# Two-layer model: attention, gated recurrence and squared-ReLU MLPs with norms

A Trainium2 kernel in Tile, and a series of changes to it. Each change is traced through the code, then its result is given.

The kernel runs attention, a first MLP, a gated linear recurrence and a second MLP on a 512 by 1024 activation, and ends with a scaled RMS normalisation. Most fp32 operands of matrix products are split into a high and a low `F32R` half, and `three` adds high-high, high-low and low-high products in one PSUM bank. Each `Mlp` works in four quarters of `DFF`, and each quarter forms its down products, and each quarter after the first its up products, from seven block products, `P1` to `P7`, whose operands are blocks or sums of blocks. The eight chunks of `x` live in the `home` pool under the tags in `HOMES`, and all but the first of the eight `low` tiles of the MLP take over the `keep` and `w3` slots when the chunks there are no longer read. Semaphores and slots come from the framework's dependency tracking, while `manual_schedule`, `issue_after` and the `Ordered` wrappers fix the order on chosen engines.

## The inputs

The reference program's inputs, by name, type and shape:

~~~text
x: float32 [1, 512, 1024]
norm_mix: float32 [2, 1024]
norm_mlp: float32 [2, 1024]
mlp_w1: float32 [2, 1024, 4096]
mlp_w2: float32 [2, 4096, 1024]
sb_w_qkv: float32 [1, 1024, 3072]
sb_w_o: float32 [1, 1024, 1024]
rg_w_in: float32 [1, 1024, 2048]
rg_conv_w: float32 [1, 4, 1024]
rg_conv_b: float32 [1, 1024]
rg_w_a: float32 [1, 16, 64, 64]
rg_b_a: float32 [1, 1024]
rg_w_x: float32 [1, 16, 64, 64]
rg_b_x: float32 [1, 1024]
rg_lambda: float32 [1, 1024]
rg_w_o: float32 [1, 1024, 1024]
norm_final: float32 [1024]
~~~

## The kernel

This version passes the check below. Parts that the changes do not touch are left out, as marked.

~~~python
from contextlib import ExitStack, nullcontext
from itertools import chain, count, islice
import numpy as np
import concourse.bass as bass
import concourse.tile as tile
from concourse import mybir
from concourse.masks import make_identity
from concourse._compat import with_exitstack
F32 = mybir.dt.float32
BF16 = mybir.dt.bfloat16
F32R = mybir.dt.float32r
AF = mybir.ActivationFunctionType
ALU = mybir.AluOpType
PSUM = bass.MemoryType.PSUM
P = 128
S = 512
D = 1024
C = D // P
DFF = 4096
H = 16
HD = 64
EPS = 1e-6
RG_C = 8.0
SCALE = HD ** -0.5
START = [
    ("x", 0), ("q", 0), ("k", 0), ("x", 1), ("n", 0), ("x", 2), ("q", 1), ("k", 1), ("s", 0), ("x", 3),
    ("s", 1), ("x", 4), ("q", 2), ("k", 2), ("s", 2), ("x", 5), ("s", 3), ("x", 6), ("q", 3), ("k", 3),
    ("s", 4), ("x", 7), ("n", 1), ("s", 5), ("s", 6), ("s", 7), ("p", 0), ("m", 0), ("m", 1),
]
WARM = 42
AHEAD = 4
CUT = 2
PACE = 23.7
SCORE0, SCORES = 12, 19
VAL0, VALS = 35, 21
HOLD = 3
LESS = 4
SUMS = 6
BROAD = 10
LATER = 1
ORDER = """
R0 fz0 fz1 fc3 Pc2 fc4 az0 xz0 az1 N W2 r Pz0 fc5 ac3 jc3 W0 n0 xz1 b0 ac4 t0 fz2 Pz1 W1 jc4 n1 h0 X1
ac5 n2 fc6 X0 b2 l0 b1 X2 jc5 G0 t1 az2 Pc3 t2 s0 fz3 h1 ac6 z1 l1 h2 W3 l2 jz2 m0 G1 z0 fc7 n3 G2 s1 X3
R4 Pc4 b3 m1 T0 t3 s2 xc6 E0 E1 fz4 T1 fz6 h3 Pc5 az3 n4 d0 b4 jz3 m2 ac7 t4 E2 T2 jc7 d1 Pz2 n5 q0 d2
h4 az4 l3 W4 k0 fz5 q1 az6 G3 q2 z2 W5 X4 Pc6 b5 k1 fz7 g0 l4 g2 xz4 jz6 t5 g1 fo0 G4 s3 n6 Pz3 y1 h5 y0
s4 m3 az5 X5 l5 az7 xz5 u1 fo1 b6 k2 fo2 T3 W7 G5 jz7 t6 Pc7 ao0 s5 z3 m4 E3 u0 Pz4 ao1 n7 y2 W6 fo3 d3
b7 u2 i1 E5 t7 q3 Pz6 ao2 X7 i0 h6 X6 l6 i2 E4 z4 T4 xo0 jo1 h7 k3 Pz5 g4 l7 jo2 m5 d4 g3 ao3 T5 G6 z5
# ... lines 48 to 50 left out
EARLY = 5
# ... lines 52 to 68 left out
):
    nc = tc.nc
    V, A, G, PE = nc.vector, nc.scalar, nc.gpsimd, nc.tensor
    small = ctx.enter_context(tc.tile_pool(name="small", bufs=1))
    const = ctx.enter_context(tc.tile_pool(name="const", bufs=1))
    wpool = ctx.enter_context(tc.tile_pool(name="wpool", bufs=4))
    work = ctx.enter_context(tc.tile_pool(name="work", bufs=2))
    psum = ctx.enter_context(tc.tile_pool(name="psum", bufs=2, space=PSUM))
    TAGS = ("acc", "acc", "t", "t", "o", "o")
    turn = [0]
    def bank(tag=None):
        if tag is None:
            tag = TAGS[turn[0] % len(TAGS)]
            turn[0] += 1
        return psum.tile([P, S], F32, tag=tag, name=f"ps_{tag}")
    def f(ap):
        return ap.bitcast(F32)
    colt = const.tile([P, cols.shape[1]], F32, tag="colt", name="colt")
    def col(name):
        o, n = COLS[name]
        return colt[:, o : o + n]
    dense_ones = work.tile([P, S], BF16, tag="sq", name="dense_ones")
    V.memset(dense_ones[:, :P], 1.0)
    ones = const.tile([P, P], F32, tag="ones", name="ones")
    V.memset(ones, 1.0)
    ident = const.tile([P, P], F32, tag="ident", name="ident")
    make_identity(nc, ident)
    eps_t = small.tile([P, 16], F32, tag="eps", name="eps_t")[:, :1]
    V.memset(eps_t, EPS)
    xgh = const.tile([P, C, S], F32R, tag="xgh", name="xgh")
    xgl = const.tile([P, C, S], F32R, tag="xgl", name="xgl")
    bh = const.tile([P, C, S], F32R, tag="bh", name="bh")
    bl = const.tile([P, C, S], F32R, tag="bl", name="bl")
# ... lines 102 to 107 left out
    def inv_rms(ps):
        r = work.tile([P, S], F32, tag="r", name="r")
# ... lines 110 to 112 left out
    class Squares:
        def __init__(self):
            self.begun = False
        def chunk(self, c, xc, last=None, pool=None, e=V):
            if not self.begun:
                self.begun = True
                self.acc = work.tile([P, S], F32, tag="r", name="ssq")
                A.activation(self.acc, xc, AF.Square)
            else:
                sq = (pool or work).tile([P, S], F32, tag="sq", name="sq")
# ... lines 123 to 125 left out
        def inv_rms(self):
            ps = bank("z")
            PE.matmul(ps, ones, self.acc, start=True, stop=True)
            return inv_rms(ps)
        def inv_squares(self, ps):
# ... lines 131 to 136 left out
            rr = small.tile([P, 2 * n], F32, tag="rr", name="rr")
# ... lines 138 to 141 left out
    ROOM, UP_AT, V_AT = 64, 16, 48
    def half_slab(pool, tag, at=0):
        if pool is not wpool:
            return pool.tile([P, C, P], F32R, tag=tag, name=tag)
        t = pool.tile([P, C * P + ROOM], F32R, tag=tag, name=tag)
        return t[:, at : at + C * P].rearrange("p (c f) -> p c f", c=C)
    def slab_parts(src, cuts, at=0):
        raw = wpool.tile([P, C, P], F32, tag="raw", name="raw", bufs=3)
        wh = half_slab(wpool, "wh", at)
        wl = half_slab(wpool, "wl", at)
        def fetch(i, queue=nc.sync):
            k = slice(*cuts[i : i + 2])
            queue.dma_start(out=raw[:, k, :], in_=src[:, k, :])
        def part(i, high=A.copy):
            k = slice(*cuts[i : i + 2])
            if high:
# ... lines 158 to 165 left out
    def slab(src, cut=1, ks=range(C), at=0):
        raws = rawpools[next(loads) % len(rawpools)]
        raw = raws.tile([P, C, P], F32, tag="raw", name="raw", bufs=3 if raws is wpool else 1)
# ... lines 169 to 178 left out
        return wh, wl
    def three(ps, ah, al, wh, wl, start, stop):
        PE.matmul(ps, wh, ah, start=start, stop=False)
        PE.matmul(ps, wl, ah, start=False, stop=False)
        PE.matmul(ps, wh, al, start=False, stop=stop)
# ... lines 184 to 196 left out
    lams = {
        n: small.tile([P, C], F32, tag=f"lam_{n}", name=n)
# ... lines 199 to 226 left out
    NB = S // P
    PAIRS = H // 2
    half = [slice(0, HD), slice(HD, P)]
    so, early = {}, {}
    home = ctx.enter_context(tc.tile_pool(name="home", bufs=1))
    HOMES = (*(("keep", 4),) * 4, *(("w3", 3),) * 3, ("osum", 1))
    def home_tile(tag, n, name):
        return home.tile([P, S], F32, tag=tag, name=name, bufs=n)
    with ExitStack() as actx:
        hp = actx.enter_context(tc.tile_pool(name="hp", bufs=2))
        sp = actx.enter_context(tc.tile_pool(name="sp", bufs=1))
        later = sp.tile([P, S], F32, tag="later", name="later")
# ... lines 239 to 244 left out
        for i in range(2):
            both = []
            for nm in ("h", "l"):
                t = sp.tile([P, 2 * P], F32R, tag=f"last{nm}{i}", name=f"last{nm}{i}")
# ... lines 249 to 252 left out
        for i in range(3):
            sc = sp.tile([P, S + 1], F32, tag=f"scan{i}", name=f"scan{i}")
# ... lines 255 to 258 left out
        def stacked(tag, parts):
            both = []
            for j in range(2):
                t = hp.tile([P, S], F32R, tag=f"{tag}{j}", name=f"{tag}{j}")
# ... lines 263 to 266 left out
        def parted(x, tag):
            xh = hp.tile([P, S], F32R, tag=f"{tag}h", name=f"{tag}h", bufs=1)
            xl = hp.tile([P, S], F32R, tag=f"{tag}l", name=f"{tag}l", bufs=1)
# ... lines 270 to 272 left out
        def q_halves(pair, ps):
            q[pair] = stacked("q", parted(ps, "x"))
        def first_halves(pq, pk):
            qh, ql = parted(pq, "x")
            h = hp.tile([P, S], F32R, tag="th", name="th", bufs=3)
            l = hp.tile([P, S], F32R, tag="tl", name="tl", bufs=3)
# ... lines 279 to 281 left out
            for j in range(2):
                for tag, two, to in (("q", (qh, ql), q), ("kh", (h, h), kh), ("kl", (l, l), kl)):
                    t = hp.tile([P, S], F32R, tag=f"{tag}{j}", name=f"{tag}{j}")
# ... lines 285 to 287 left out
        def k_halves(pair, ps):
            ks = hp.tile([P, S], F32, tag="ks", name="ks", bufs=1)
# ... lines 290 to 293 left out
        def xg_step(ps, k, wh, wl):
            three(ps, xgh[:, k, :], xgl[:, k, :], wh[:, k, :], wl[:, k, :], k == 0, k == C - 1)
# ... lines 296 to 306 left out
        warm = bank("z")
        for _ in range(WARM):
            PE.matmul(warm[:, :P], dense_ones[:, :P], dense_ones[:, :P], start=True, stop=True)
        xcs = [home_tile(tag, n, "x0") for tag, n in HOMES]
        parts = [slab_parts(w_qk[i, 0], (0, 2, 4, 6, 8)) for i in range(2)]
        parts += [slab_parts(w_qk[i, 1], (0, 4, 8)) for i in range(2)]
        parts += [slab_parts(w_v[0, i], (0, 4, 8), V_AT) for i in range(2)]
        first = [bank(tag) for tag in ("acc", "acc", "t")]
        sums = hp.tile([P, S], F32, tag="early", name="ssq")
        odd = hp.tile([P, S], F32, tag="ks", name="odd", bufs=1)
        sqs = [sums, odd, *(sc[:, :S] for sc in scans)]
        sqs += [work.tile([P, S], F32, tag=tag, name="sq") for tag in ("sq", "sq", "r")]
        others = {getattr(mybir.EngineType, e) for e in ("Activation", "DVE", "Pool", "SP")}
        with tc.manual_schedule(engines=others):
            A.dma_start(out=colt, in_=cols)
            parts[1][2](0, A)
            A.activation(small.tile([P, 1], F32, tag="rt", name="early", bufs=2), eps_t, AF.Sqrt)
            for c in range(C):
                nc.sync.dma_start(out=xcs[c], in_=xT[:, c, :])
                if c in (0, 2, 4, 6):
                    for j in range(2 if c else 1):
                        parts[j][2](c // 2)
                if c in (1, 7):
                    parts[2][2](c // 7)
            for j in range(3, 6):
                for i in range(2):
                    parts[j][2](i)
            def first_products():
                units = [(0, k) for k in range(C)]
                for k, at in enumerate((2, 3, 5, 7)[:AHEAD]):
                    units.insert(at, (2, k))
                for j, k in units:
                    for n, (low, y) in enumerate(((0, xgh), (0, xgl), (1, xgh))):
                        for i in ((0, 1) if j == 0 else (j,)):
                            PE.matmul(
                                first[i], parts[i][low][:, k, :], y[:, k, :], start=k == n == 0,
                                stop=k == C - 1 and n == 2,
                            )
                first_halves(*first[:2])
# ... lines 346 to 359 left out
        def inverse():
# ... lines 361 to 366 left out
            rc, rp, rn = (small.tile([P, NB], F32, tag=n, name=n) for n in ("rc", "rp", "rn"))
            diag = work.tile([P, S], F32, tag="sq", name="diag")
            with tc.high_priority():
                norm["root"] = A.activation(rc, pc[:, :NB], AF.Sqrt, bias=eps_t, scale=1.0 / D)
                V.reciprocal(rc, rc)
                with tc.issue_after(norm["root"].ins):
                    A.activation(
                        small.tile([P, 1], F32, tag="rt", name="early", bufs=2), eps_t, AF.Sigmoid
# ... lines 375 to 384 left out
            r = work.tile([P, S], F32, tag="r", name="r")
# ... lines 386 to 389 left out
        def v_steps(m, tags=("acc",) * NB):
# ... lines 391 to 399 left out
            for t in range(NB):
                ts = slice(t * P, (t + 1) * P)
                ps = bank(tags[t])[:, : 2 * P]
                for k in range(C):
# ... lines 404 to 407 left out
                    if k == C - 1:
                        vt = hp.tile([P, 4, P], F32R, tag=f"v{t}", name=f"v{t}")
# ... lines 410 to 418 left out
        def so_part(c):
            wh, wl = slab(w_so[c], ks=range(EARLY))
            ps = bank("acc")
            for k in range(EARLY):
                three(ps, bh[:, k, :], bl[:, k, :], wh[:, k, :], wl[:, k, :], k == 0, k == EARLY - 1)
                if k == EARLY - 1:
                    early[c] = hp.tile([P, S], F32, tag="early", name="early")
# ... lines 426 to 434 left out
        def so_more(c, k):
            ps, wh, wl = so[c]
            three(ps, bh[:, k, :], bl[:, k, :], wh[:, k, :], wl[:, k, :], False, k == C - 1)
            yield
# ... lines 439 to 446 left out
            def __init__(self, tiles, k0):
                self.tiles = [t.rearrange("p (k f) -> p k f", f=P) for t in tiles]
                self.k0 = k0
            def __getitem__(self, at):
                k = at[1] - self.k0
                return self.tiles[k // 4][:, k % 4, :]
        def late_slab(c, k0, tags):
            raw = wpool.tile([P, C, P], F32, tag="raw", name="raw", bufs=3)
            nc.sync.dma_start(out=raw[:, k0:, :], in_=w_so[c][:, k0:, :])
            n = (C - k0 + 3) // 4
            tiles = [hp.tile([P, S], F32R, tag=t, name=t) for t in tags]
# ... lines 458 to 465 left out
        def score_steps(pair):
            for j in range(2):
                for qb in range(NB):
# ... lines 469 to 476 left out
                    wt = pool.tile([P, n], F32, tag=f"w{qb}", name=f"w{qb}", bufs=3)
# ... lines 478 to 498 left out
        lows = []
        def low():
            pair, o = lows.pop()
            V.tensor_tensor(bl[:, pair, :], o, f(bh[:, pair, :]), ALU.subtract)
        def value_steps(pair):
            po, ready, left = {}, {}, {}
            o = None
            def turn(j, kb):
                n = S - kb * P
                tr = bank("t")
                for qb in range(kb, NB):
                    PE.transpose(
                        tr[:, (qb - kb) * P : (qb - kb + 1) * P],
                        w[pair, j, qb][:, kb * P : (kb + 1) * P], ident,
                    )
                if kb < NB - 1:
                    th = hp.tile([P, S], F32R, tag="th", name="th", bufs=3)
                    tl = hp.tile([P, S], F32R, tag="tl", name="tl", bufs=3)
                    dh, dl, q0 = th[:, :n], tl[:, :n], kb * P
                    ready[j, kb] = dh, dl, q0
                else:
                    mh, ml = lasts[j]
                    dh, dl, q0 = mh[:, P:], ml[:, P:], (kb - 1) * P
                    ready[j, kb] = mh, ml, q0
                with tc.high_priority():
                    A.copy(dh, tr[:, :n])
                    left[j, kb] = V.tensor_tensor(dl, tr[:, :n], f(dh), ALU.subtract)
            def times(j, kb):
                nonlocal o
                if o is None:
                    o = home_tile("osum", 1, "osum")
                if kb == 0:
                    po[j] = bank("o")
                mh, ml, q0 = ready[j, kb]
                vt = v[pair // 2, kb][:, pair % 2 * 2 + j, :]
                PE.matmul(po[j][:, q0:], vt, mh, start=kb == 0, stop=False)
                PE.matmul(po[j][:, q0:], vt, ml, start=False, stop=kb == NB - 1)
                if kb == NB - 1:
                    tmp = hp.tile([HD, S], F32, tag="otmp", name="otmp", bufs=1)
                    A.copy(tmp, po[j][HD:, :])
                    V.tensor_tensor(o[half[j], :], po[j][:HD, :], tmp, ALU.add)
# ... lines 540 to 560 left out
        held_halves = []
        def hold_halves(*which):
            held_halves.append(which)
        def qk(pair):
# ... lines 565 to 582 left out
        LATE = AHEAD + sum(n for _, n in fill)
# ... lines 584 to 633 left out
    def add_x(c, ps):
        V.tensor_tensor(x[c], x[c], ps, ALU.add)
    def residual(srcs, gname, begun={}, ready={}):
        for c in range(C):
            add_x(c, begun[c][0] if c in begun else dense(srcs[c], bh, bl, halves=ready.get(c)))
            halves(gname, c, x[c])
    residual(w_so, "mlp0", so, so_next)
    NQ = DFF // D
    HS = S // 2
    BLOCKS = 7
    class Ordered:
        def __init__(self, e):
            self.e, self.on, self.prev = e, False, None
# ... lines 647 to 654 left out
        def turn(self, on):
            self.on, self.prev = on, None
    class Mlp:
        PRODUCTS = {
# ... lines 659 to 666 left out
        SOURCES = {"b11": (0, 0), "b12": (0, 1), "b21": (1, 0), "b22": (1, 1)}
        BANKS = "oottaazz"
        def __init__(self, ctx, layer):
            self.layer, self.sq, self.first = layer, Squares(), None
            self.V, self.A = Ordered(V), Ordered(A)
            self.mp = ctx.enter_context(tc.tile_pool(name=f"mlp{layer}", bufs=2))
            self.c = [
                self.mp.tile([P, 2, S], F32, tag=f"c{i}", name=f"c{i}", bufs=1) for i in range(4)
# ... lines 675 to 678 left out
            self.bp = self.blocks.enter_context(tc.tile_pool(name=f"blocks{layer}", bufs=2))
            self.u, self.lows, self.s3, self.slots = {}, {}, [], None
            self.s41 = self.bp.tile([P, C // 2, S], F32R, tag="s41", name="s41", bufs=1)
        def y(self, t, h):
            return self.c[t // 2 * 2 + h][:, t % 2, :]
        def bank(self):
            tag = self.BANKS[next(self.turns) % 8]
            return bank("acc" if tag == "a" else tag)
        def u_tile(self, p):
            if p:
                self.u[p] = self.u_tile(0)
            elif p not in self.u:
                self.u[p] = self.mp.tile([P, 2, 4, HS], F32, tag="u", name="u", bufs=1)
            return self.u[p]
        def square(self, t):
            self.squares = self.A.activation(t, t, AF.Square)
        def squared(self, c):
# ... lines 696 to 708 left out
        def places(self, p):
            if p not in self.a:
# ... lines 711 to 717 left out
                else:
                    self.a[p] = [
                        self.bp.tile([P, 2, BLOCKS, HS], F32R, tag=t, name=t, bufs=1)
                        for t in ("sh", "sl")
                    ]
            return self.a[p]
        def split(self, p, i, of, to):
            h, l = (t[:, i, to, :] for t in self.places(p))
            u = self.u[p][:, i, of, :]
            self.A.copy(h, u)
            self.ready = self.V.tensor_tensor(l, u, f(h), ALU.subtract)
        SUMS = (
            (2, 3, 2, ALU.subtract), (3, 0, 3, ALU.subtract), (0, 2, 0, ALU.subtract), (1, 0, 1, ALU.add),
        )
        def sums(self, p, i, of=slice(4)):
            u = self.u[p]
            for out, x, y, op in self.SUMS[of]:
                self.V.tensor_tensor(u[:, i, out, :], u[:, i, x, :], u[:, i, y, :], op)
        def xa(self, block, k):
            lo, hi = slice(0, HS), slice(HS, S)
            if block in (0, 1, 2):
# ... lines 739 to 745 left out
            return self.s41[:, k, ts], self.lows[C // 2 + k][:, ts]
        def s2(self, k):
            return (bh, bl)[k // 2][:, C - 1, k % 2 * HS : (k % 2 + 1) * HS]
        def sums_of_x(self, k):
# ... lines 750 to 755 left out
            for out, a, b, op in (
                (v[:, hi], u[:, hi], v[:, hi], ALU.subtract),
                (u[:, hi], u[:, lo], u[:, hi], ALU.subtract),
                (u[:, lo], v[:, hi], u[:, lo], ALU.subtract),
                (v[:, lo], u[:, lo], v[:, lo], ALU.add),
            ):
                self.V.tensor_tensor(out, a, b, op)
        def low(self, c):
            n = len(self.lows)
            if n == 0:
                t = self.mp.tile([P, S], F32R, tag="low", name="low", bufs=1)
            else:
                tag, bufs = HOMES[0] if n % 2 else HOMES[C // 2]
                t = home.tile([P, S], F32R, tag=tag, name="low", bufs=bufs)
            self.lows[c] = t
            return t
        def halves_of_sums(self, k):
            lo, hi = slice(0, HS), slice(HS, S)
            u, v = x[k], x[C // 2 + k]
            if k % 2 == 0:
                self.s3.append(work.tile([P, S], F32R, tag="r", name="s3"))
            s3 = self.s3[-1][:, hi if k % 2 else lo]
            low = self.low(k)
            self.A.copy(self.s2(k), u[:, lo])
            self.V.tensor_tensor(low[:, lo], u[:, lo], f(self.s2(k)), ALU.subtract)
            self.A.copy(s3, u[:, hi])
            self.V.tensor_tensor(low[:, hi], u[:, hi], f(s3), ALU.subtract)
            low = self.low(C // 2 + k)
            self.A.copy(self.s41[:, k, :], v)
            self.V.tensor_tensor(low, v, f(self.s41[:, k, :]), ALU.subtract)
        def replace(self):
            for i, t in enumerate(self.s3):
                self.A.copy(xgh[:, 2 * i : 2 * i + 2, HS:], f(t).rearrange("p (k n) -> p k n", k=2))
        def slots_of(self, p):
            if p == 0:
# ... lines 791 to 793 left out
            return [
                work.tile([P, S], F32, tag=t, name="u").rearrange("p (i n) -> p i n", i=2) for t in tags
            ]
        def split_slot(self, p, t, to):
            h, l = (a[:, :, to, :] for a in self.places(p))
            self.A.copy(h, t)
            self.V.tensor_tensor(l, t, f(h), ALU.subtract)
        def up(self, name, w, ps, new):
            block = self.PRODUCTS[name][0]
            w = [t.rearrange("p j (k n) -> p (j k) n", n=2 * P) for t in w]
# ... lines 804 to 813 left out
        FROM_DOWN = {
# ... lines 815 to 817 left out
        FROM_UP = {
# ... lines 819 to 827 left out
        def load(self, units, *ats):
            for g, tag in ats:
                t = self.bp.tile([P, 2, S], F32, tag=f"b{self.slots[g, tag]}", name=tag, bufs=1)
                nc.sync.dma_start(out=t.rearrange("p j n -> p (j n)"), in_=units[g]["src"](tag))
                units[g][tag] = t
        def from_up(self, q4):
            return self.units(
                [
# ... lines 836 to 841 left out
            )
        def from_down(self, q4):
            return self.units(
                [
# ... lines 846 to 860 left out
        def source(self, unit, name):
            b = self.PRODUCTS[name][1]
            if b == "b21":
                t = wpool.tile([P, C, P], F32, tag="raw", name="raw", bufs=3)
# ... lines 865 to 876 left out
        FAR = "P7", "P4"
        def times(self, name, g, i, w, ps, new, cols=slice(0, S)):
            block = self.PRODUCTS[name][0]
            ts = slice(i * P, (i + 1) * P)
            wh, wl = w
            for jj in range(2):
                h, l = (t[:, jj, block, ts] for t in self.a[g])
                first, last = new and g == jj == 0, g == jj == 1
                for n, (m, y) in enumerate(((h, wh), (h, wl), (l, wh))):
                    PE.matmul(
                        ps, m, y[:, jj, cols], start=first and n == 0,
                        stop=last and n == 2, skip_group_check=not new,
                    )
        def collect(self, name, i, ps, cols=slice(0, S)):
            out, less = self.PRODUCTS[name][4:]
            y = self.c[out][:, i, cols]
            t = NB * less + out // 2 * 2 + i
            scale = self.rr[:, t : t + 1]
            if (out, i) in self.begun:
                self.gained = self.V.scalar_tensor_tensor(y, ps, scale, y, ALU.mult, ALU.add)
            else:
                self.begun.add((out, i))
                A.activation(y, ps, AF.Identity, scale=scale)
        ORDERS = {
            "mid": "P1 0 P5 0 P1 1 P2 0 P5 1 P6 0 P6 1 P3 0 P3 1 P7 0 P7 1 P2 1 P4 0 P4 1",
            "last": "P1 0 P5 0 P1 1 P2 0 P5 1 P2 1 P6 0 P6 1 P3 0 P3 1 P7 0 P7 1 P4 0 P4 1",
        }
        def order(self, kind):
            order = self.ORDERS[kind].split()
            return [(name, int(g)) for name, g in zip(order[::2], order[1::2])]
        def part(self, sums, name, g, w):
            to = self.PRODUCTS[name][3]
            if to not in sums:
                sums[to] = [self.bank() for _ in range(2)]
            block, new = self.PRODUCTS[name][0], name in ("P1", "P5", "P2")
            wh, wl = w
            steps = [(low, i, j) for low in range(2) for i in range(2) for j in range(2)]
            for low, i, j in steps:
                h, l = (t[:, j, block, i * P : (i + 1) * P] for t in self.a[g])
                for m, y in ((h, wl),) if low else ((h, wh), (l, wh)):
                    PE.matmul(
                        sums[to][i], m, y[:, j, :],
                        start=new and g == j == low == 0 and m is h,
                        stop=g == low == j == 1, skip_group_check=not new,
                    )
        OPEN_AT = 36
        UP = "P1", "P5", "P6", "P3", "P7", "P2", "P4"
        STEPS = 28
        def run(self, first, between, end):
            steps = []
            for q4 in range(NQ):
                kind = "last" if self.layer and q4 == NQ - 1 else "mid"
                if q4:
                    steps += [("up", q4, p, name) for p in range(2) for name in self.UP]
                steps += [("down", q4, g, name) for name, g in self.order(kind)]
            units, ws, sums, us = {("down", 0): first}, {}, {}, {}
            def place(i):
                return (i + self.STEPS // 2) % self.STEPS
            def unit(i):
                kind, q4, g, _ = steps[i]
                return units[kind, q4][g]
            done, made = set(), {}
            FARS = [("P6", 0)]
            def add(i, ahead=1):
                if i >= len(steps) or i in done or steps[i][3] not in ("P5", "P6"):
                    return
                *what, name = steps[i]
                far = what[0] == "down" and (name, what[2]) in FARS
                if ahead > (5 if far else 2 if name == "P5" else what[0] == "up"):
                    return
                if steps.index((*what, {"P5": "P1", "P6": "P5"}[name])) in made:
                    done.add(i)
                    self.added(unit(i), name, far=far)
            def make(i):
                if i >= len(steps):
                    return
                name = steps[i][3]
                kind, q4, p, name = steps[i]
                at = 0
                if kind == "up":
                    at = self.OPEN_AT if (p, name) == (0, "P1") else UP_AT
                ws[i] = made[i] = self.operand(self.source(unit(i), name), at)
                for before, x in (("P5", "P7"), ("P6", "P4")):
                    if name == before:
                        self.added(unit(i), x)
            def prepare(i, then=None):
                if i < len(steps) and steps[i][0] == "up":
                    if steps[i][3] == "P7" or steps[i][1:] == (1, 0, "P4"):
                        return
                for n, name in ((i - 2, "P4"), (i - 1, "P7")):
                    if n in range(len(steps)) and n not in made and steps[n][3] == name and i > 2:
                        make(n)
                if i < len(steps) and steps[i][0] == "down":
                    add(i, 0)
                    if waiting and place(i) in (20, 22, 23):
                        self.split_slot(*waiting.pop(0))
                make(i)
                if then:
                    then()
                for n in range(i + 1, i + 6):
                    add(n, n - i)
            def last_sums(u, which):
                for to, a, b, how in which:
                    self.V.tensor_tensor(u[to], u[a], u[b], how)
            def load(i):
# ... lines 982 to 995 left out
                elif at == 22 and q4 < NQ - 1:
                    units["up", q4 + 1] = self.from_up(q4 + 1)
                    self.load(units["up", q4 + 1], (0, "b11"), (0, "b12"), (0, "b22"), (1, "b11"))
                elif at == 25 and q4 < NQ - 1:
                    self.load(units["up", q4 + 1], (1, "b12"), (1, "b22"))
            def prepare_or_hold(i, then=None):
                if i + 1 < len(steps) and steps[i + 1][0] == "up" and steps[i + 1][3] == "P1":
                    held.append(i + 4)
                else:
                    prepare(i + 4, then)
            def leave(i):
                if i < 0:
                    return
                kind, q4, p, name = steps[i]
                bank = sums[kind, q4, p if kind == "up" else 0][self.PRODUCTS[name][3]]
                if kind == "down":
                    ahead = q4 == 0 and place(i) == 25
                    if ahead:
                        prepare_or_hold(i, lambda: self.halves_of_sums(3))
                    if p:
                        for n in range(2):
                            self.collect(name, n, bank[n])
                    if not ahead:
                        prepare_or_hold(i)
                    if q4 == 0:
                        k = {19: 2, 20: 2, 24: 3}.get(place(i))
                        if k:
                            (self.sums_of_x if place(i) in (19, 24) else self.halves_of_sums)(k)
                        if place(i) == 26:
                            self.replace()
                    return
                u, three = us[p], bank.rearrange("p (i n) -> p i n", i=2)
                keep = {"P1": 0, "P6": 1, "P5": 2, "P7": 3}.get(name)
                if keep is not None:
                    self.A.copy(u[keep], three)
                if held:
                    prepare(held.pop())
                    if p:
                        self.sums(0, slice(0, 2), slice(1, 4))
                at, x, y, op = {
                    "P3": (1, three, u[1], ALU.subtract),
                    "P7": (2, u[2], u[3], ALU.subtract),
                    "P2": (0, u[0], three, ALU.add),
                    "P4": (3, three, None, None),
                }.get(name, (None,) * 4)
                if op:
                    self.V.tensor_tensor(u[at], x, y, op)
                if name == "P4":
                    self.A.activation(u[3], three, AF.Relu)
                    self.square(u[3])
                    if p:
                        last_sums(u, self.SUMS[:2])
                if later:
                    later.pop()()
                prepare_or_hold(i)
                if op:
                    def rest(u=u, at=at):
                        self.A.activation(u[at], u[at], AF.Relu)
                        self.square(u[at])
                        if p:
                            self.split_slot(p, u[at], at)
                    if p and name == "P3":
                        later.append(rest)
                    else:
                        rest()
                    if name == "P2" and not p:
                        self.split(p, slice(0, 2), slice(0, 3), slice(0, 3))
                elif name == "P4" and p:
                    last_sums(u, self.SUMS[2:3])
                    self.split_slot(p, u[2], 5)
                    last_sums(u, self.SUMS[3:])
                    waiting[:] = [(p, u[j], 3 + j) for j in (0, 1, 3)]
                elif name == "P4":
                    self.sums(p, slice(0, 2), slice(1))
                elif name in ("P5", "P6") and p:
                    n = ("P5", "P6").index(name)
                    self.split(0, n, slice(0, 4), slice(3, 7))
            waiting, later, held = [], [], []
            make(0)
            add(1)
            make(1)
# ... lines 1077 to 1079 left out
            self.squared(C - 1)
            self.split(1, 1, slice(0, 3), slice(0, 3))
            make(2)
            self.sums(1, 1)
            add(4, 2)
            make(3)
            self.split(1, 1, slice(0, 4), slice(3, 7))
            between(C - 1)
            for i, (kind, q4, g, name) in enumerate(steps):
                load(i)
                leave(i - 1)
# ... lines 1091 to 1106 left out
        def quarters(self, between, end):
            for c in range(C - 1):
                self.squared(c)
                p, i = c // 4, c % 4 // 2
                if c % 2:
                    self.split(p, i, slice(0, 3), slice(0, 3))
                    self.sums(p, i)
                    self.split(p, i, slice(0, 4), slice(3, 7))
                if c == 0:
                    units = self.from_down(0)
                    self.load(units, *self.FROM_UP)
                if c < 2:
                    for n in range(4 * c, 4 * c + 4):
                        self.sq.chunk(n, x[n], e=V)
                if c == C - 2:
                    self.rr = self.sq.inv_squares(self.bank())
                between(c)
                k = c - 4
                if k in (0, 1):
                    with tc.issue_after(self.squares.ins):
                        self.sums_of_x(k)
                        self.halves_of_sums(k)
            self.run(units, between, end)
            self.blocks.close()
    with ExitStack() as mctx:
        mlp = Mlp(mctx, 0)
        dram = mctx.enter_context(tc.tile_pool(name="dram", bufs=1, space=bass.MemoryType.DRAM))
        away = dram.tile([P, C, S], F32, tag="away", name="away")
# ... lines 1135 to 1145 left out
        def end(ws, xs):
            for i in range(2):
                for g in range(2):
                    mlp.times("P4", g, i, ws[g], xs[i], False)
                mlp.collect("P4", i, xs[i])
                if i == 0:
                    for c in range(4, C):
                        feature(c, "zzoo"[c - 4])
                        squares.chunk(c, x[c], e=G)
# ... lines 1155 to 1177 left out
        with tc.tile_pool(name="squares", bufs=4) as pool:
# ... lines 1179 to 1181 left out
    wmore = wctx.enter_context(tc.tile_pool(name="wmore", bufs=2))
    with ExitStack() as rctx:
        rp1 = rctx.enter_context(tc.tile_pool(name="rp1", bufs=1))
        rp2 = rctx.enter_context(tc.tile_pool(name="rp2", bufs=2))
        GW = 3
        gates_h, gates_l = (
            rp1.tile([P, GW, 2, P], F32R, tag=t, name=t) for t in ("gh", "gl")
# ... lines 1189 to 1192 left out
        def gate_raw(c0):
            t = rp1.tile([P, 4, 2, HD], F32, tag="graw", name="graw")
# ... lines 1195 to 1197 left out
        OV, OA = Ordered(V), Ordered(A)
# ... lines 1199 to 1202 left out
        def gate_high(c):
            for wh, _, raw in gate_blocks(c):
                OA.copy(wh, raw)
        def gate_low(c):
            for wh, wl, raw in gate_blocks(c):
                OV.tensor_tensor(wl, raw, f(wh), ALU.subtract)
# ... lines 1209 to 1211 left out
        SLABS = "c2 z0 z1 c3 c4 c5 z2 c6 z3 c7 z4 z6 z5 z7".split()
        ws = {"c2": third}
        raws, fetched, made = {}, count(), count(3)
        def fetch(key):
            i = int(key[1:]) + (C if key[0] == "c" else 0)
            pool = wmore if next(fetched) % 4 == 3 else wpool
            raws[key] = pool.tile([P, C, P], F32, tag="raw", name="raw", bufs=3 if pool is wpool else 1)
# ... lines 1219 to 1225 left out
        def weights_low(key):
            wh, wl = ws[key]
            OV.tensor_tensor(wl, raws.pop(key), f(wh), ALU.subtract)
# ... lines 1229 to 1232 left out
        TURNS = ["t", "t", "o", *("acc", "acc", "t", "t") * 3]
# ... lines 1234 to 1241 left out
        def norm():
            ps["norm"] = bank("z")
            PE.matmul(ps["norm"], ones, sq.acc, start=True, stop=True)
        def rms():
            nonlocal r
            r = work.tile([P, S], F32, tag="r", name="r")
            OA.activation(r, ps.pop("norm"), AF.Sqrt, bias=eps_t, scale=1.0 / D)
        def inverse():
            OV.reciprocal(r, r)
        def scaled(c):
            OV.tensor_tensor(ps[f"c{c}"], ps[f"c{c}"], r, ALU.mult)
        def taps_of(c):
            return [cw[:, i * C + c : i * C + c + 1] for i in range(4)]
        def first_tap(c):
            aa[c], xc[c], om[c] = (
                rp1.tile([P, S], F32, tag=t, name=t, bufs=n)
# ... lines 1258 to 1269 left out
        def high(c):
            i = C - 4 + c % 4
            gin[c] = bh[:, i, :], bl[:, i, :]
            OA.copy(gin[c][0], xc[c])
        def low(c):
            OV.tensor_tensor(gin[c][1], xc[c], f(gin[c][0]), ALU.subtract)
        def gates(c):
# ... lines 1277 to 1285 left out
        def sigmoids(c):
            for t, p, b in zip((aa, om), pg.pop(c), ("b_a", "b_x")):
                OA.activation(t[c], p, AF.Sigmoid, bias=col(b)[:, c : c + 1])
        def gated_input(c):
            OV.tensor_tensor(xc[c], om[c], xc[c], ALU.mult)
        def tanh(c):
            OA.activation(om[c], aa[c], AF.Tanh, scale=c4[:, c : c + 1])
        def exp(c):
            a0[c] = rp2.tile([P, S], F32, tag="a0", name="a0")
            OA.activation(a0[c], aa[c], AF.Exp, scale=c8[:, c : c + 1])
        def decay(c):
            d = rp2.tile([P, S], F32, tag="d", name="d")
# ... lines 1298 to 1300 left out
        def root(c):
            OA.activation(om[c], om[c], AF.Sqrt)
        def recur(c):
            OV.tensor_tensor(xc[c], xc[c], om[c], ALU.mult)
            OV.tensor_tensor_scan(om[c], aa[c], xc[c], 0.0, ALU.mult, ALU.add)
        def gate(c):
            z[c] = rp1.tile([P, S], F32, tag="z", name="z", bufs=6)
            OV.tensor_tensor(z[c], ps.pop(f"z{c}"), r, ALU.mult)
        def gelu(c):
            OA.activation(z[c], z[c], AF.Gelu_apprx_tanh)
        def times_gate(c):
            OV.tensor_tensor(z[c], om[c], z[c], ALU.mult)
        def out_high(c):
            OA.copy(bh[:, c, :], z[c])
        def out_low(c):
            OV.tensor_tensor(bl[:, c, :], z[c], f(bh[:, c, :]), ALU.subtract)
        STEPS = {
# ... lines 1318 to 1339 left out
    with ExitStack() as mctx:
        lp = mctx.enter_context(tc.tile_pool(name="last", bufs=1))
# ... lines 1342 to 1355 left out
        EG = Ordered(G)
# ... lines 1357 to 1362 left out
        A.activation(lp.tile([P, 1], F32, tag="rt", name="early"), eps_t, AF.Sqrt)
        ss = lp.tile([P, 40], F32, tag="ss", name="ss")[:, : 3 * NB]
        ss = ss.rearrange("p (t i) -> p t i", t=NB)
        bias = lp.tile([P, NB], F32, tag="bias", name="bias")
        def square(t, h, i, cols=slice(0, S), end=False):
            junk = work.tile([P, S], F32, tag="sq", name="junk")
            A.activation(
                junk[:, cols], mlp.y(t, h)[:, cols], AF.Square, accum_out=ss[:, t, i : i + 1]
            )
            if not end:
                return A.activation(
                    bias[:, t : t + 1], ss[:, t, i : i + 1], AF.Identity,
                    bias=bias[:, t : t + 1] if i else eps_t, scale=1.0 / D,
                )
        def scaled(t, h, cols=slice(0, S), behind=None):
            if behind is not None:
                seen = lp.tile([P, 1], F32, tag="seen", name="seen")
                EG.tensor_copy(seen, behind[:, :1])
            y = mlp.y(t, h)[:, cols]
            EG.tensor_tensor(y, y, gb[h][:, cols], ALU.mult)
        def root(t, i):
            rt = small.tile([P, 1], F32, tag="rt", name="rt", bufs=2)
            A.activation(rt, ss[:, t, i : i + 1], AF.Sqrt, bias=bias[:, t : t + 1], scale=1.0 / D)
            V.reciprocal(rt, rt)
            return rt
        def store(t, h, cols=slice(0, S)):
            nc.sync.dma_start(
                out=out[t * P : (t + 1) * P, h * S + cols.start : h * S + cols.stop],
                in_=mlp.y(t, h)[:, cols],
            )
        def both(t, h, rt, cols=slice(0, S), last=None):
            y = mlp.y(t, h)[:, cols]
            with tc.issue_after(last.ins) if last else nullcontext():
                done = V.scalar_tensor_tensor(y, y, rt, gb[h][:, cols], ALU.mult, ALU.mult)
            store(t, h, cols)
            return done
        def one(t, h, rt, cols=slice(0, S), e=A, last=None):
            y = mlp.y(t, h)[:, cols]
            if e is A:
                with tc.issue_after(last.ins) if last else nullcontext():
                    A.activation(y, y, AF.Copy, scale=rt)
            else:
                V.tensor_scalar(y, y, rt, None, ALU.mult)
            store(t, h, cols)
        def end(ws, xs):
            EG.turn(True)
            for t in range(2):
                square(t, 0, 0)
                scaled(t, 0)
                square(t, 1, 1, end=True)
                rt = root(t, 1)
                one(t, 0, rt)
                both(t, 1, rt, last=mlp.gained)
            square(2, 1, 0)
            scaled(2, 1)
            square(3, 1, 0)
            scaled(3, 1, behind=mlp.y(1, 1))
            for i in range(2):
                mlp.collect("P4", i, xs[i])
            ps = mlp.bank()
            for g in range(2):
                mlp.times("P4", g, 0, ws[g], ps, True)
            mlp.collect("P4", 0, ps)
            square(2, 0, 1, end=True)
            two = root(2, 1)
            parts = [slice(i * HS, (i + 1) * HS) for i in range(2)]
            for i, cols in enumerate(parts):
                ps = mlp.bank()[:, :HS]
                for g in range(2):
                    mlp.times("P4", g, 1, ws[g], ps, True, cols)
                with tc.issue_after(scaled_two.ins) if i else nullcontext():
                    mlp.collect("P4", 1, ps, cols)
                sq = square(3, 0, 1 + i, cols, end=i == 1)
                if i == 0:
                    scaled_two = both(2, 0, two)
                    one(2, 1, two, last=sq)
                    scaled(3, 0, cols, behind=mlp.y(2, 0))
            rt = root(3, 2)
            both(3, 0, rt, parts[1])
            one(3, 1, rt)
            one(3, 0, rt, parts[0], V)
        end.ready = factors
        mlp.quarters(between, end)
COLS = {}
_n = 0
# ... lines 1448 to 1453 left out
def _slabs(w):
    k, n = w.shape
    w = w.reshape(k // D, C, P, n // P, P).transpose(0, 3, 2, 1, 4)
    return np.ascontiguousarray(w.reshape(-1, P, C, P))
def _col(v):
    return v.reshape(-1, P).T
def kernel(**inputs):
# ... lines 1461 to 1493 left out
    args = [
        nc.dram_tensor(f"in_{k}", a.shape, mybir.dt.from_np(a.dtype), kind="ExternalInput").ap()
        for k, a in arrays.items()
    ]
    args.append(nc.dram_tensor("out_0", (S, D), F32, kind="ExternalOutput").ap())
# ... lines 1499 to 1503 left out
~~~

## The check

Each version is built for the chip and then run in the instruction-level simulator with its race detector on. The run must end, and the outputs must be finite and agree with the reference within bounds. A version can fail by a data race (a PSUM bank conflict among them), a semaphore race, a deadlock, NaN or inf, wrong values, a read of memory that it has not written, or a refusal by the build. The simulator fills memory that was never written with NaN and refuses most reads of bytes that still belong to an earlier tile. Tile gives a tile its slot at its first write; tiles of one tag take their slots in the order in which the code first writes them, while other ready work may be reordered; a deadlock over slots is found when the kernel is built.

## Change 1, to the kernel above

~~~diff
--- before.py
+++ after.py
@@ -769,20 +769,25 @@
                 t = home.tile([P, S], F32R, tag=tag, name="low", bufs=bufs)
             self.lows[c] = t
             return t
-        def halves_of_sums(self, k):
+        def halves_of_sums(self, k, which=(0, 1)):
             lo, hi = slice(0, HS), slice(HS, S)
             u, v = x[k], x[C // 2 + k]
             if k % 2 == 0:
                 self.s3.append(work.tile([P, S], F32R, tag="r", name="s3"))
             s3 = self.s3[-1][:, hi if k % 2 else lo]
-            low = self.low(k)
-            self.A.copy(self.s2(k), u[:, lo])
-            self.V.tensor_tensor(low[:, lo], u[:, lo], f(self.s2(k)), ALU.subtract)
-            self.A.copy(s3, u[:, hi])
-            self.V.tensor_tensor(low[:, hi], u[:, hi], f(s3), ALU.subtract)
-            low = self.low(C // 2 + k)
-            self.A.copy(self.s41[:, k, :], v)
-            self.V.tensor_tensor(low, v, f(self.s41[:, k, :]), ALU.subtract)
+            for n in (k, C // 2 + k):
+                if n not in self.lows:
+                    self.low(n)
+            if 0 in which:
+                low = self.lows[k]
+                self.A.copy(self.s2(k), u[:, lo])
+                self.V.tensor_tensor(low[:, lo], u[:, lo], f(self.s2(k)), ALU.subtract)
+                self.A.copy(s3, u[:, hi])
+                self.V.tensor_tensor(low[:, hi], u[:, hi], f(s3), ALU.subtract)
+            if 1 in which:
+                low = self.lows[C // 2 + k]
+                self.A.copy(self.s41[:, k, :], v)
+                self.V.tensor_tensor(low, v, f(self.s41[:, k, :]), ALU.subtract)
         def replace(self):
             for i, t in enumerate(self.s3):
                 self.A.copy(xgh[:, 2 * i : 2 * i + 2, HS:], f(t).rearrange("p (k n) -> p k n", k=2))
@@ -1009,18 +1014,17 @@
                 kind, q4, p, name = steps[i]
                 bank = sums[kind, q4, p if kind == "up" else 0][self.PRODUCTS[name][3]]
                 if kind == "down":
-                    ahead = q4 == 0 and place(i) == 25
-                    if ahead:
-                        prepare_or_hold(i, lambda: self.halves_of_sums(3))
                     if p:
                         for n in range(2):
                             self.collect(name, n, bank[n])
-                    if not ahead:
-                        prepare_or_hold(i)
+                    ahead = q4 == 0 and place(i) == 25
+                    prepare_or_hold(i, (lambda: self.halves_of_sums(3, (1,))) if ahead else None)
                     if q4 == 0:
                         k = {19: 2, 20: 2, 24: 3}.get(place(i))
                         if k:
                             (self.sums_of_x if place(i) in (19, 24) else self.halves_of_sums)(k)
+                        if ahead:
+                            self.halves_of_sums(3, (0,))
                         if place(i) == 26:
                             self.replace()
                     return
~~~

The split in `halves_of_sums` can now run as two parts, and at place 25 the `collect` calls come first, then part 1 inside `prepare_or_hold`, then part 0. Two things are to be checked: whether the `low` tiles of each tag are first written in the order in which `self.low` makes them, and whether `self.s2(3)`, `s3` and `self.lows[3]` are written before `replace` and the up products read them.

`self.low` counts its tiles: an odd `n` gives `HOMES[0]`, tag `keep` with 4 slots, and an even `n` above 0 gives `HOMES[C // 2]`, tag `w3` with 3. For `k` equal to 3 the new loop still makes `lows[3]` with `n` 6 and `lows[7]` with `n` 7, so the order inside each tag stands. `keep` is also the home of chunks 0 to 3 of `x`. `lows[4]`, `lows[5]` and `lows[6]` hold three of its slots for `xa`, and `x[3]` holds the fourth.

Part 1 comes first, and its `self.V.tensor_tensor(low, v, f(self.s41[:, k, :]), ALU.subtract)` is the first write of `lows[7]`. It needs the slot of `x[3]`. `x[3]` is `u`, and its last readers are the copies and subtractions of part 0. Those subtractions go through the same `self.V`, an `Ordered` that carries `prev`, so they stand behind the write.

At the second place part 0 precedes `replace` in the code, but its subtractions never start. `lows[7]` waits for `x[3]`, `x[3]` for these subtractions, and they for `lows[7]`: the build finds a deadlock.

Verdict: it deadlocks.

Result: the version deadlocked.

~~~text
DeadlockException: Deadlock detected!
Tile x_5897 (needed by I-5898, InstDMACopy from kernel.py::1166) is waiting for a slot of tag 'osum' of pool 'home' (bufs=1); all of that tag's slots are held by x_3114.
Tile b11_4016 (needed by I-4017, InstDMACopy from kernel.py::836) is waiting for a slot of tag 'b4' of pool 'blocks0' (bufs=1); all of that tag's slots are held by b11_3762.
Tile b12_4018 (needed by I-4019, InstDMACopy from kernel.py::836) is waiting for a slot of tag 'b5' of pool 'blocks0' (bufs=1); all of that tag's slots are held by b12_3764.
Tile b11_4020 (needed by I-4021, InstDMACopy from kernel.py::836) is waiting for a slot of tag 'b1' of pool 'blocks0' (bufs=1); all of that tag's slots are held by b22_3766.
[cut]
~~~

## Change 2, to the kernel above

~~~diff
--- before.py
+++ after.py
@@ -769,7 +769,7 @@
                 t = home.tile([P, S], F32R, tag=tag, name="low", bufs=bufs)
             self.lows[c] = t
             return t
-        def halves_of_sums(self, k):
+        def halves_of_sums(self, k, which=(0, 1)):
             lo, hi = slice(0, HS), slice(HS, S)
             u, v = x[k], x[C // 2 + k]
             if k % 2 == 0:
@@ -1009,18 +1009,17 @@
                 kind, q4, p, name = steps[i]
                 bank = sums[kind, q4, p if kind == "up" else 0][self.PRODUCTS[name][3]]
                 if kind == "down":
-                    ahead = q4 == 0 and place(i) == 25
-                    if ahead:
-                        prepare_or_hold(i, lambda: self.halves_of_sums(3))
                     if p:
                         for n in range(2):
                             self.collect(name, n, bank[n])
-                    if not ahead:
-                        prepare_or_hold(i)
+                    ahead = q4 == 0 and place(i) == 25
+                    prepare_or_hold(i, (lambda: self.halves_of_sums(3, (1,))) if ahead else None)
                     if q4 == 0:
                         k = {19: 2, 20: 2, 24: 3}.get(place(i))
                         if k:
                             (self.sums_of_x if place(i) in (19, 24) else self.halves_of_sums)(k)
+                        if ahead:
+                            self.halves_of_sums(3, (0,))
                         if place(i) == 26:
                             self.replace()
                     return
~~~

`halves_of_sums` gains a parameter `which`, and place 25 now runs `collect` first and calls the function twice, once inside `prepare_or_hold` and once after it. Two things are to be checked: whether the two calls together request no more `low` tiles than the `keep` and `w3` slots can hold, and whether `self.lows[3]` and `self.lows[7]` name fully written tiles when the up products read them.

The diff adds `which` to the signature and leaves the body alone, so each of the two calls runs all of `halves_of_sums(3)`. In the first, `self.low` makes `lows[3]` with `n` 6 under `w3` and `lows[7]` with `n` 7 under `keep`. `keep` has 4 slots: `lows[4]`, `lows[5]` and `lows[6]` hold three, and the fourth belongs to `x[3]`.

`x[3]` is `u`, and the second call reads it again, in `self.V.tensor_tensor(low[:, lo], u[:, lo], f(self.s2(k)), ALU.subtract)` among others. Its slot is free only after those reads. The subtractions among them go through `self.V`, an `Ordered` that carries `prev`, behind the first call's write of `lows[7]`. That write waits for the slot, the slot for the second call, and the second call for that write: a deadlock at build.

The second call holds another fault. `len(self.lows)` is then 8, so both its tiles go to `w3`, and `lows[1]`, `lows[2]` and the new `lows[3]` leave no slot for the new `lows[7]`. It lies behind the first circle. At the second place the up products are never reached.

Verdict: it deadlocks.

Result: the version deadlocked.

~~~text
DeadlockException: Deadlock detected!
Tile x_5905 (needed by I-5906, InstDMACopy from kernel.py::1161) is waiting for a slot of tag 'osum' of pool 'home' (bufs=1); all of that tag's slots are held by x_3114.
Tile b11_4024 (needed by I-4025, InstDMACopy from kernel.py::831) is waiting for a slot of tag 'b4' of pool 'blocks0' (bufs=1); all of that tag's slots are held by b11_3762.
Tile b12_4026 (needed by I-4027, InstDMACopy from kernel.py::831) is waiting for a slot of tag 'b5' of pool 'blocks0' (bufs=1); all of that tag's slots are held by b12_3764.
Tile b11_4028 (needed by I-4029, InstDMACopy from kernel.py::831) is waiting for a slot of tag 'b1' of pool 'blocks0' (bufs=1); all of that tag's slots are held by b22_3766.
[cut]
~~~

## Change 3, to the kernel above

~~~diff
--- before.py
+++ after.py
@@ -318,13 +318,14 @@
         sqs += [work.tile([P, S], F32, tag=tag, name="sq") for tag in ("sq", "sq", "r")]
         others = {getattr(mybir.EngineType, e) for e in ("Activation", "DVE", "Pool", "SP")}
         with tc.manual_schedule(engines=others):
-            A.dma_start(out=colt, in_=cols)
-            parts[1][2](0, A)
+            nc.sync.dma_start(out=colt, in_=cols)
+            for j in range(2):
+                parts[j][2](0, A)
             A.activation(small.tile([P, 1], F32, tag="rt", name="early", bufs=2), eps_t, AF.Sqrt)
             for c in range(C):
                 nc.sync.dma_start(out=xcs[c], in_=xT[:, c, :])
-                if c in (0, 2, 4, 6):
-                    for j in range(2 if c else 1):
+                if c in (2, 4, 6):
+                    for j in range(2):
                         parts[j][2](c // 2)
                 if c in (1, 7):
                     parts[2][2](c // 7)
@@ -1009,14 +1010,11 @@
                 kind, q4, p, name = steps[i]
                 bank = sums[kind, q4, p if kind == "up" else 0][self.PRODUCTS[name][3]]
                 if kind == "down":
-                    ahead = q4 == 0 and place(i) == 25
-                    if ahead:
-                        prepare_or_hold(i, lambda: self.halves_of_sums(3))
                     if p:
                         for n in range(2):
                             self.collect(name, n, bank[n])
-                    if not ahead:
-                        prepare_or_hold(i)
+                    ahead = q4 == 0 and place(i) == 25
+                    prepare_or_hold(i, (lambda: self.halves_of_sums(3)) if ahead else None)
                     if q4 == 0:
                         k = {19: 2, 20: 2, 24: 3}.get(place(i))
                         if k:
@@ -1385,25 +1383,24 @@
             A.activation(rt, ss[:, t, i : i + 1], AF.Sqrt, bias=bias[:, t : t + 1], scale=1.0 / D)
             V.reciprocal(rt, rt)
             return rt
-        def store(t, h, cols=slice(0, S)):
-            nc.sync.dma_start(
+        def store(t, h, cols=slice(0, S), queue=nc.sync):
+            queue.dma_start(
                 out=out[t * P : (t + 1) * P, h * S + cols.start : h * S + cols.stop],
                 in_=mlp.y(t, h)[:, cols],
             )
         def both(t, h, rt, cols=slice(0, S), last=None):
             y = mlp.y(t, h)[:, cols]
             with tc.issue_after(last.ins) if last else nullcontext():
-                done = V.scalar_tensor_tensor(y, y, rt, gb[h][:, cols], ALU.mult, ALU.mult)
+                V.scalar_tensor_tensor(y, y, rt, gb[h][:, cols], ALU.mult, ALU.mult)
             store(t, h, cols)
-            return done
-        def one(t, h, rt, cols=slice(0, S), e=A, last=None):
+        def one(t, h, rt, cols=slice(0, S), e=A, last=None, queue=nc.sync):
             y = mlp.y(t, h)[:, cols]
             if e is A:
                 with tc.issue_after(last.ins) if last else nullcontext():
                     A.activation(y, y, AF.Copy, scale=rt)
             else:
                 V.tensor_scalar(y, y, rt, None, ALU.mult)
-            store(t, h, cols)
+            store(t, h, cols, queue)
         def end(ws, xs):
             EG.turn(True)
             for t in range(2):
@@ -1430,16 +1427,16 @@
                 ps = mlp.bank()[:, :HS]
                 for g in range(2):
                     mlp.times("P4", g, 1, ws[g], ps, True, cols)
-                with tc.issue_after(scaled_two.ins) if i else nullcontext():
-                    mlp.collect("P4", 1, ps, cols)
+                mlp.collect("P4", 1, ps, cols)
                 sq = square(3, 0, 1 + i, cols, end=i == 1)
                 if i == 0:
-                    scaled_two = both(2, 0, two)
+                    both(2, 0, two)
                     one(2, 1, two, last=sq)
                     scaled(3, 0, cols, behind=mlp.y(2, 0))
             rt = root(3, 2)
             both(3, 0, rt, parts[1])
-            one(3, 1, rt)
+            for cols in parts:
+                one(3, 1, rt, cols, queue=A)
             one(3, 0, rt, parts[0], V)
         end.ready = factors
         mlp.quarters(between, end)
~~~

The change swaps queues for the first loads, runs `collect` before `halves_of_sums(3)`, drops the ordering behind `scaled_two`, and scales and stores `mlp.y(3, 1)` in two column halves. Two things are to be checked: whether the `raw` slots and queue order under `manual_schedule` let every `fetch` proceed, and whether each column of `mlp.y(3, 1)` is scaled by `rt` exactly once before its store reads it.

Six `slab_parts` tiles share tag `raw` with `bufs=3`. The code first writes those of `parts[0]` and `parts[1]` on `A`, then `parts[2]` at `c` equal to 1, which fills the three slots. `parts[0]` and `parts[1]` have four pieces: piece 0 on `A`, and `c // 2` equal to 1, 2, 3 on `nc.sync`. `parts[2]` gets `c // 7` equal to 0 and 1. The fetches that need a freed slot are those of `range(3, 6)`, behind all eight loads of `xcs` and all ten pieces of the first three tiles, so no load that a release needs stands behind them. `halves_of_sums(3)` stays one call that reads `x[3]` before it writes `lows[7]`.

`parts` is columns 0 to 255 and 256 to 511. Each `one(3, 1, rt, cols, queue=A)` scales its slice in place once and stores that slice. The store reads what the activation wrote, a tracked dependency, and the DMA page of the Trainium skill puts such a wait on the issuing sequencer before dispatch. `rt` comes from `root(3, 2)` above. The dropped `scaled_two` edge carried no data, and the second `collect` writes columns 256 to 511 only.

Verdict: it passes the check.

Result: the version passed the check.

## Change 4, to the kernel above

~~~diff
--- before.py
+++ after.py
@@ -910,15 +910,19 @@
                 sums[to] = [self.bank() for _ in range(2)]
             block, new = self.PRODUCTS[name][0], name in ("P1", "P5", "P2")
             wh, wl = w
-            steps = [(low, i, j) for low in range(2) for i in range(2) for j in range(2)]
-            for low, i, j in steps:
-                h, l = (t[:, j, block, i * P : (i + 1) * P] for t in self.a[g])
-                for m, y in ((h, wl),) if low else ((h, wh), (l, wh)):
-                    PE.matmul(
-                        sums[to][i], m, y[:, j, :],
-                        start=new and g == j == low == 0 and m is h,
-                        stop=g == low == j == 1, skip_group_check=not new,
-                    )
+            h, l = self.a[g]
+            rounds = ((h, wh), (l, wh)), ((h, wl),)
+            if (name, g) == ("P1", 1):
+                rounds = ((h, wh),), ((h, wl),), ((l, wh),)
+            for n, pairs in enumerate(rounds):
+                for i in range(2):
+                    for j in range(2):
+                        for a, y in pairs:
+                            PE.matmul(
+                                sums[to][i], a[:, j, block, i * P : (i + 1) * P], y[:, j, :],
+                                start=new and g == j == n == 0 and a is h,
+                                stop=g == j == 1 and n == len(rounds) - 1, skip_group_check=not new,
+                            )
         OPEN_AT = 36
         UP = "P1", "P5", "P6", "P3", "P7", "P2", "P4"
         STEPS = 28
@@ -1028,6 +1032,10 @@
                 keep = {"P1": 0, "P6": 1, "P5": 2, "P7": 3}.get(name)
                 if keep is not None:
                     self.A.copy(u[keep], three)
+                if behind_copy:
+                    behind_copy.pop()()
+                if name == "P6" and p:
+                    self.split(0, 0, slice(0, 4), slice(3, 7))
                 if held:
                     prepare(held.pop())
                     if p:
@@ -1041,10 +1049,16 @@
                 if op:
                     self.V.tensor_tensor(u[at], x, y, op)
                 if name == "P4":
-                    self.A.activation(u[3], three, AF.Relu)
-                    self.square(u[3])
+                    def fourth():
+                        self.A.activation(u[3], three, AF.Relu)
+                        self.square(u[3])
                     if p:
+                        fourth()
                         last_sums(u, self.SUMS[:2])
+                    else:
+                        behind_copy.append(
+                            lambda: (fourth(), self.sums(0, slice(0, 2), slice(1)))
+                        )
                 if later:
                     later.pop()()
                 prepare_or_hold(i)
@@ -1065,12 +1079,9 @@
                     self.split_slot(p, u[2], 5)
                     last_sums(u, self.SUMS[3:])
                     waiting[:] = [(p, u[j], 3 + j) for j in (0, 1, 3)]
-                elif name == "P4":
-                    self.sums(p, slice(0, 2), slice(1))
-                elif name in ("P5", "P6") and p:
-                    n = ("P5", "P6").index(name)
-                    self.split(0, n, slice(0, 4), slice(3, 7))
-            waiting, later, held = [], [], []
+                elif name == "P6" and p:
+                    self.split(0, 1, slice(0, 4), slice(3, 7))
+            waiting, later, held, behind_copy = [], [], [], []
             make(0)
             add(1)
             make(1)
@@ -1385,8 +1396,8 @@
             A.activation(rt, ss[:, t, i : i + 1], AF.Sqrt, bias=bias[:, t : t + 1], scale=1.0 / D)
             V.reciprocal(rt, rt)
             return rt
-        def store(t, h, cols=slice(0, S)):
-            nc.sync.dma_start(
+        def store(t, h, cols=slice(0, S), queue=nc.sync):
+            queue.dma_start(
                 out=out[t * P : (t + 1) * P, h * S + cols.start : h * S + cols.stop],
                 in_=mlp.y(t, h)[:, cols],
             )
~~~

The change reorders the matmuls of `part` for the second `P1` unit, defers the first half's `P4` activation and sum through `behind_copy`, moves one split to `P6`, and gives `store` a queue argument. Two things are to be checked: whether each bank in `sums[to]` keeps one correct accumulation with its `start` and `stop` flags, and whether `fourth` reads its bank and updates `u` before `self.sums(0, slice(0, 2), slice(1, 4))`.

For every unit but `("P1", 1)`, `rounds` is the high and low rows against `wh`, then the high rows against `wl`, the sequence of the old `steps`. `start` needs `g == j == n == 0` and `a is h`, so it falls on one matmul per bank, the first. For `("P1", 1)` there are three rounds of 2 by 2 matmuls: 12, the same 12 products. `g` is 1, so none has `start`, and `stop` falls on round 2 at `j` 1. The PSUM page of the Trainium skill says a matmul without the first flag adds where an earlier one left the `has_written` bit set, so only the order of addends differs.

The first half's `P4` appends its lambda, and `prepare_or_hold` appends to `held` because the next step is `P1`. At the leave of that `P1`, `behind_copy.pop()()` stands above `if held:`. `fourth` writes `u[3]` from its own call's `three`, whose bank is not released before this read, `SUMS[0]` follows, and then `self.sums(0, slice(0, 2), slice(1, 4))` runs. Both splits, for index 0 and index 1, come at the second half's `P6`, before any down step of that quarter. `store` keeps `nc.sync` by default.

Verdict: it passes the check.

Result: the version passed the check.

## Change 5, to the kernel above

~~~diff
--- before.py
+++ after.py
@@ -1065,12 +1065,9 @@
                     self.split_slot(p, u[2], 5)
                     last_sums(u, self.SUMS[3:])
                     waiting[:] = [(p, u[j], 3 + j) for j in (0, 1, 3)]
-                elif name == "P4":
-                    self.sums(p, slice(0, 2), slice(1))
-                elif name in ("P5", "P6") and p:
-                    n = ("P5", "P6").index(name)
-                    self.split(0, n, slice(0, 4), slice(3, 7))
-            waiting, later, held = [], [], []
+                elif name == "P6" and p:
+                    self.split(0, 1, slice(0, 4), slice(3, 7))
+            waiting, later, held, behind_copy = [], [], [], []
             make(0)
             add(1)
             make(1)
~~~

The change removes the sum after the first half's `P4` and the split after the second half's `P5`, keeps the `P6` split, and adds a list `behind_copy`. Two things are to be checked: whether `u[2]` of the first half receives the first entry of `SUMS` before the other entries use it, and whether blocks 3 to 6 at index 0 of `self.places(0)` are written before `part` reads them.

`SUMS[0]` is `(2, 3, 2, ALU.subtract)`: it sets `u[2]` to `u[3]` minus `u[2]`. For the first half it was issued by `self.sums(p, slice(0, 2), slice(1))` at `P4`, and the diff deletes that branch. `behind_copy` is created empty and carries nothing. `P4` still writes the squared `u[3]`, but at the second half's `P1` the call `self.sums(0, slice(0, 2), slice(1, 4))` goes on from the plain `u[2]`. Its entry `(0, 2, 0, ALU.subtract)` gives a wrong `u[0]`, and `(1, 0, 1, ALU.add)` carries that into `u[1]`. Blocks 3, 4 and 5 are built from these three.

The deleted branch at `P5` and `P6` called `self.split(0, n, slice(0, 4), slice(3, 7))` for `n` 0 and 1. The branch that replaces it passes 1 only. Blocks 3 to 6 at index 0 keep what `quarters` wrote there at `c` equal to 1, for quarter 0.

In quarters 1 to 3, `part` with `g` 0 reads those stale blocks at `j` 0 and the wrong sums at `j` 1. All are finite, so the output is wrong by value.

Verdict: it gives wrong values.

Result: the version gave wrong values.

~~~text
output 0 (1, 512, 1024): relative error 7.779e-01 (under 2e-2 is asked for); farthest at (0, 353, 215): 16.022640228271484 for -27.8100643157959
~~~
